# A change to a kernel

A Trainium2 kernel in raw Bass. Each change is traced through the code before it is run; then its result is given, and at the end why.

## The inputs

From the reference program:

~~~python
D_MODEL = 1024
BATCH = 1
SEQ = 256
DEPTH = 2
CTX_LEN = 256
GRID_W = 64
EPS = 1e-6
N_MOD = 6
HEAD_DIM = 64
ATTN_WIDTH = D_MODEL // 2
N_HEADS = ATTN_WIDTH // HEAD_DIM
N_KV_HEADS = 2
Q_PER_KV = N_HEADS // N_KV_HEADS
ROPE_THETA = 10000.0
ATTN_BLOCK = 128
SSD_WIDTH = D_MODEL - ATTN_WIDTH
SSD_HEAD_DIM = 64
SSD_HEADS = SSD_WIDTH // SSD_HEAD_DIM
SSD_GROUPS = 2
HEADS_PER_GROUP = SSD_HEADS // SSD_GROUPS
D_STATE = 128
CONV_WIDTH = 5
SSD_CHUNK = 128
D_FF = -(-8 * D_MODEL // (3 * 256)) * 256
Q_DIM = N_HEADS * HEAD_DIM
KV_DIM = N_KV_HEADS * HEAD_DIM
BC_DIM = SSD_GROUPS * D_STATE
XBC_DIM = SSD_WIDTH + 2 * BC_DIM
IN_DIM = Q_DIM + 2 * KV_DIM + SSD_WIDTH + XBC_DIM + SSD_HEADS
IN_SPLITS = (Q_DIM, Q_DIM + KV_DIM, Q_DIM + 2 * KV_DIM, Q_DIM + 2 * KV_DIM + SSD_WIDTH,
             Q_DIM + 2 * KV_DIM + SSD_WIDTH + XBC_DIM)
N_HEADS_2 = D_MODEL // HEAD_DIM
N_KV_HEADS_2 = 4
GROUP = N_HEADS_2 // N_KV_HEADS_2
RMS_EPS = 1e-6
NEG_INF = -1e30
def setup_inputs(seed=0):
    out = dict(first_inputs(seed))
    for name, value in second_inputs(seed + 1).items():
        if name != "x":
            out[name + "_2"] = value
    return out
def setup_inputs(seed=0):
    import zlib
    import numpy as np
    out = dict(_drawn_inputs(seed))
    spreads = {}
    factors = {'q_norm': 8.0,
     'k_norm': 8.0,
     'conv_b': 3.399,
     'd_skip': 2.742,
     'attn_gain_2': 3.714,
     'b_ada_2': 3.697,
     'kv_gain_2': 8.0,
     'b_kv_ada_2': 8.0,
     'cmp_pe_k_2': 5.642}
    for name, (base, spread) in spreads.items():
        noise = np.random.default_rng([zlib.crc32(name.encode()), seed]).standard_normal(out[name].shape)
        drawn = base * np.exp(spread * noise) if base else spread * noise
        out[name] = jnp.asarray(drawn.astype(out[name].dtype))
    for name, factor in factors.items():
        out[name] = (out[name] * factor).astype(out[name].dtype)
    return out
~~~

## The kernel

This version passes the check below. Parts that the changes do not touch are left out, as marked.

~~~python
import math
import numpy as np
import concourse.bass as bass
from concourse import mybir
F32 = mybir.dt.float32
I32 = mybir.dt.int32
U32 = mybir.dt.uint32
F32R = mybir.dt.float32r
ALU = mybir.AluOpType
ACT = mybir.ActivationFunctionType
AX = mybir.AxisListType.X
P = 128
# ... lines 13 to 20 left out
LAT, CTX = 0, 1
# ... lines 22 to 32 left out
class Engine:
    def __init__(self, nc, engine, name):
        self.e, self.sem, self.n, self.met = engine, nc.alloc_semaphore(name), 0, {}
    def now(self):
        return (self.sem, self.n)
    def wait(self, *marks):
        for sem, value in marks:
            if value > self.met.get(sem.name, 0):
                self.e.wait_ge(sem, value)
                self.met[sem.name] = value
    def op(self, f, *a, after=(), **k):
        self.wait(*after, self.now())
        return self.free(f, *a, **k)
    def put(self, f, *a, after=(), **k):
        self.wait(*after)
        return self.free(f, *a, **k)
    def free(self, f, *a, **k):
        f(*a, **k).then_inc(self.sem, 1)
        self.n += 1
        return self.now()
class Slot:
    def __init__(self, nc, name, ap):
        self.ap, self.sem, self.n, self.reader = ap, nc.alloc_semaphore(name), 0, None
def bc(ap, axis, n):
    shape = list(ap.shape)
    return ap.unsqueeze(axis).broadcast_to(shape[:axis] + [n] + shape[axis:])
def constants():
    p = np.arange(P)
    tri = (p[:, None] <= p[None, :]).astype(np.float32)
    c = {"ident": np.eye(P, dtype=np.float32), "ones": np.ones((P, P), np.float32)}
    c["tri"] = np.stack([tri, tri.T], 1)
# ... lines 64 to 70 left out
    c["inv"] = np.broadcast_to(inv.astype(np.float32), (P, 32)).copy()
# ... lines 72 to 77 left out
    c["iota"] = np.broadcast_to(np.arange(P, dtype=np.float32), (P, P)).copy()
# ... lines 79 to 81 left out
def build(nc, i, out):
    sp = Engine(nc, nc.sync, "s_sp")
    pe = Engine(nc, nc.tensor, "s_pe")
    ve = Engine(nc, nc.vector, "s_ve")
    ac = Engine(nc, nc.scalar, "s_ac")
# ... lines 87 to 120 left out
    psum = nc.alloc_psum_tensor("psum", [P, 8, 512], F32)
    bank_free = [[] for _ in range(8)]
    ccol = sb("ccol", [P, 3, KD])
    s_cond = nc.alloc_semaphore("s_cond")
# ... lines 125 to 127 left out
    s_x = nc.alloc_semaphore("s_x")
# ... lines 129 to 136 left out
    s_par, s_late = nc.alloc_semaphore("s_par"), nc.alloc_semaphore("s_late")
# ... lines 138 to 152 left out
    tri = const["tri"][:].rearrange("p (d i) -> p d i", d=2)
# ... lines 154 to 176 left out
    def ask_late_params():
# ... lines 178 to 180 left out
        for l in range(2):
            late_param(qkn[:, l, 0, :], i["q_norm"][l].partition_broadcast(P))
            late_param(qkn[:, l, 1, :], i["k_norm"][l].partition_broadcast(P))
            for d, way in enumerate(("fwd", "bwd")):
                late_param(dtp[:, l, 0, d, :], i["dt_bias_" + way][l].partition_broadcast(P))
                late_param(dtp[:, l, 1, d, :], i["a_log_" + way][l].partition_broadcast(P))
            late_param(dtp[:, l, 2, 0, :], i["d_skip"][l].partition_broadcast(P))
# ... lines 188 to 200 left out
    s_row = nc.alloc_semaphore("s_row")
# ... lines 202 to 206 left out
    def bank_for_pe(b):
        pe.wait(*bank_free[b])
        return psum[:, b, :]
    def read_by(b, *marks):
        bank_free[b] = list(marks)
    def keep_busy(b, n):
        bk = bank_for_pe(b)
        for _ in range(n):
            t.matmul(bk[:, 0:256], ident[:], bc(ident[:], 1, 2), start=True, stop=True)
# ... lines 216 to 224 left out
    def fetch(slot, *pairs):
        if slot.reader:
            sp.wait(slot.reader)
# ... lines 228 to 231 left out
    s_bias = [nc.alloc_semaphore(f"s_bias{u}") for u in range(2)]
    s_kept = [nc.alloc_semaphore(f"s_kept{u}") for u in range(2)]
# ... lines 234 to 240 left out
    for (name, w, b, nt, first, m, gs) in jobs:
        col_of[name] = sb("col_" + name, [P, len(gs), m, 2, KD])
        if nt == 3:
            row_of[name] = nc.dram_tensor("rows_" + name, (m, 6 * D), F32).ap()
# ... lines 245 to 247 left out
    FIRST, MB = 8, 7
    upto, last_dot = [5 * KD], []
    first_slots = [Slot(nc, f"s_first{u}", nc.alloc_sbuf_tensor_at(f"first{u}", [P, 2048], F32, offset=placed(c)))
                   for u, c in enumerate((25696, 20544, 22592, 14336))]
    def fetch_half(n):
        (name, w, b, nt, first, m, gs), j = mod_tiles[n // KD]
# ... lines 254 to 261 left out
        if slot.reader:
            sp.wait(slot.reader)
# ... lines 264 to 270 left out
    def load_bias(q):
        if q < len(mod_tiles):
            (name, w, b, nt, first, m, gs), j = mod_tiles[q]
            u = q % 2
            po.wait((s_kept[u], kept_n[u]), turned_out[u], *last_dot)
            for g in range(4):
                c0 = (4 * j + g) * 512
                nc.gpsimd.dma_start(stage[32 * g + first:32 * g + first + m, u, :], b[c0:c0 + 512].partition_broadcast(m)).then_inc(
                    s_bias[u], 16)
            bias_n[u] += 64
    def store_gates(q, summed):
        (name, w, b, nt, first, m, gs), j = mod_tiles[q]
        u = q % 2
        if nt == 3 and j > 0:
            po.wait(summed)
            for g in ((0, 1) if j == 1 else (2, 3)):
                c0 = (4 * j + g) * 512
                nc.gpsimd.dma_start(row_of[name][0:m, c0:c0 + 512], stage[32 * g + first:32 * g + first + m, u, :]).then_inc(
# ... lines 289 to 291 left out
    def modulations():
        load_bias(0)
        fresh = True
        for q, ((name, w, b, nt, first, m, gs), j) in enumerate(mod_tiles):
# ... lines 296 to 298 left out
            for k in range(KD):
# ... lines 300 to 303 left out
                if fresh:
                    pe.wait(*bank_free[MB])
# ... lines 306 to 313 left out
                if ends:
                    summed = ve.op(v.tensor_tensor, stage[:, u], stage[:, u], psum[:, MB, :], ALU.add,
                                   after=[pe.now(), (s_bias[u], bias_n[u])])
                    read_by(MB, summed)
                yield ("half", n)
            store_gates(q, summed)
            if q > 0:
                yield ("sum", q)
            pe.wait(summed, params)
# ... lines 323 to 329 left out
            for c, pair, which in {0: ((1, 0, 0), (0, 1, 0)), 1: ((1, 1, 1),), 2: ((0, 0, 1),)}[j]:
                for half in range(2):
                    part = slice(HD * half, HD * half + HD)
                    dst, src = col_of[name][part, which, :, c, :], cols[part, 2 * pair + half]
                    if c == 0:
                        ve.put(v.scalar_tensor_tensor, dst, src, 1.0, bc(gcol[part, gs[which], :], 1, m), ALU.add, ALU.mult,
# ... lines 336 to 365 left out
        bk = bank_for_pe(6)
# ... lines 367 to 370 left out
    def rotations():
# ... lines 372 to 376 left out
        posf = few[:, 0:NT]
# ... lines 378 to 381 left out
        ve.op(v.tensor_scalar, kk, kk, magic, None, ALU.subtract)
# ... lines 383 to 395 left out
    s_grow = [nc.alloc_semaphore(f"s_grow{u}") for u in range(2)]
# ... lines 397 to 411 left out
    def next_gate(u):
        if grow_of and len([1 for x_ in asked if x_[1] == u]) == 0:
# ... lines 414 to 417 left out
            nc.gpsimd.dma_start(grow[:, u, :], row_of[job][s, blk * D:(blk + 1) * D].partition_broadcast(P)).then_inc(s_grow[u], 16)
# ... lines 419 to 431 left out
        ac.op(a.activation, dst, m_, ACT.Sqrt, after=[ve.now()])
        ve.op(v.reciprocal, dst, dst, after=[ac.now()])
# ... lines 434 to 445 left out
    def low(lo, src, hi):
        return v.tensor_tensor(one_pass(lo), src, one_pass(hi), ALU.subtract)
# ... lines 448 to 459 left out
    fs = {n: nc.alloc_semaphore("s_f" + n) for n in names}
# ... lines 461 to 465 left out
    def hold(engine, sem, value):
        if not isinstance(value, int) or value > 0:
            engine.wait_ge(sem, value)
    def open_slots():
        ws, ds = [w_slots[(ring["w"] + u) % 2] for u in range(2)], [d_slots[(ring["d"] + u) % 2] for u in range(2)]
        for s in ws + ds:
            if s.reader:
                sp.wait(s.reader)
# ... lines 474 to 483 left out
    def at(name, start, n, plain=False):
        place = pool0 + 4 * start if plain else placed(start)
        buf = nc.alloc_sbuf_tensor_at(name, [P, n], F32, offset=place)
        views[buf.name] = nc.alloc_sbuf_tensor_at(name + "_r", [P, n], F32R, offset=place)
        return buf
# ... lines 489 to 494 left out
    TB = 4
# ... lines 496 to 500 left out
    kdup = at("kdup", 15104, 1024)[:].rearrange("p (t g a f) -> p t g a f", t=TB, g=2, a=2)
    qrot = at("qrot", 13312, 1024)[:].rearrange("p (t h f) -> p t h f", t=2, f=HD)
    xbcT = at("xbcT", 16384, 4160)[:].rearrange("p (b s q) -> p b s q", b=8, s=2)
    kvd = at("kvd", 20544, 1056)[:].rearrange("p (t n) -> p t n", t=TB)
    qd = at("qd", 21600, 2048)[:].rearrange("p (t n) -> p t n", t=TB)
    zs = at("zs", 23648, 2048)[:].rearrange("p (t n) -> p t n", t=TB)
    cacc = at("cacc", 23648, 1024)[:].rearrange("p (a s q) -> p a s q", a=2, s=2)
    qsq = at("qsq", 23648, 2048)[:]
    xtok = at("xtok", 25696, 2048)[:].rearrange("p (t n) -> p t n", t=TB)
    btok = at("btok", 27744, 1024)[:].rearrange("p (t n) -> p t n", t=TB)
    kT = at("kT", 28768, 1024)[:].rearrange("p (g q) -> p g q", g=2)
    dts = at("dts", 29792, 512)[:].rearrange("p (n d t h) -> p n d t h", n=8, d=2, t=TB)
    few = at("few", 30304, 128)[:]
    krot1 = at("krot1", 23648, 512)[:]
    kdup1 = at("kdup1", 21600, 1024)[:].rearrange("p (t g a f) -> p t g a f", t=TB, g=2, a=2)
    Pj = at("Pj", 0, 2048)[:].rearrange("p (a n) -> p a n", a=2)
    PTj = at("PTj", 2048, 2048)[:].rearrange("p (a n) -> p a n", a=2)
    dec = at("dec", 4096, 2048)[:].rearrange("p (d h q) -> p d h q", d=2, h=8)
# ... lines 519 to 523 left out
    ysq = at("ysq", 12800, 512)[:]
    smat = at("smat", 13312, 1024)[:].rearrange("p (t g q) -> p t g q", t=TB, g=2)
    qT = at("qT", 14336, 2048)[:].rearrange("p (t j q) -> p t j q", t=TB, j=4)
    osb = at("osb", 16384, 4096)[:].rearrange("p (t n) -> p t n", t=TB)
# ... lines 528 to 530 left out
        ac.op(a.activation, dst, m_, ACT.Sqrt, after=[ve.now()])
        ve.op(v.reciprocal, dst, dst, after=[ac.now()])
# ... lines 533 to 547 left out
    s_broad, s_dotrow = nc.alloc_semaphore("s_broad"), nc.alloc_semaphore("s_dotrow")
# ... lines 549 to 552 left out
    def broadcast_condition(src):
        po.wait(*turned_out, (s_kept[0], kept_n[0]), (s_kept[1], kept_n[1]), ve.now())
        nc.gpsimd.dma_start(cond, src.partition_broadcast(P)).then_inc(s_broad, 16)
# ... lines 556 to 561 left out
    def fetch_dot(limit):
        n = dot_asked[0]
        if n < limit:
            dot_asked[0] += 1
            slot = dot_slots[n % 2]
            sp.wait(slot.reader)
# ... lines 568 to 570 left out
    def dot(limit):
# ... lines 572 to 584 left out
        if k == KD - 1:
            gains_at = {"ada0": (4, 6), "kv": (8,), "ada1": (5, 7)}[name]
            summed = ve.op(v.tensor_tensor, column, column, dot_bias[:, n // KD, :], ALU.add)
            if which is None:
                po.wait(summed)
# ... lines 590 to 603 left out
        ve.op(v.reciprocal, dst, dst, after=[rooted])
# ... lines 605 to 607 left out
    def squares(tt, halves, scrap, done, which=(0, 1)):
        parts, marks = st[:, 18 + 8 * tt:20 + 8 * tt], []
        for h in which:
            marks.append(ac.put(a.activation, scrap(h), halves(h), ACT.Square, accum_out=parts[:, h:h + 1], after=[done[h]]))
        return marks
    def onward(s, tt, rows_, done, squared, gain, temp, sets, banks, ready, freed=(), t0=0, busy=0):
# ... lines 614 to 632 left out
        for h in range(2):
            hs = slice(h * 512, (h + 1) * 512)
            squared.append(ac.put(a.activation, temp[:, hs], x[:, s, tt, hs], ACT.Square, accum_out=parts[:, h:h + 1],
# ... lines 636 to 651 left out
        for which, hi, lo in sets:
            c_ = cols_for[which]
            lower(0)
            for half in range(2):
                b, engine = banks[half], (ve, ac)[half]
# ... lines 657 to 673 left out
                if which == sets[-1][0] or banks[0] == banks[1]:
                    read_by(b, engine.now())
                if hi is None:
                    ready.setdefault((which, t0 + tt), []).append(engine.now())
                else:
                    rounded = ac.put(a.activation, one_pass(hi[:, ks]), lo[:, ks], ACT.Copy, after=[engine.now()])
# ... lines 680 to 694 left out
    class Line:
# ... lines 696 to 705 left out
        def fetch_w(self, n):
# ... lines 707 to 710 left out
            if slot.reader:
                sp.wait(slot.reader)
# ... lines 713 to 720 left out
        def fetch_d(self, n):
# ... lines 722 to 724 left out
            if slot.reader:
                sp.wait(slot.reader)
# ... lines 727 to 784 left out
        def downs(self, n, tts, groups=range(4)):
            first, last = n % self.per == 0, n % self.per == self.per - 1
            pe.wait(self.d_low[n])
            for tt in tts:
                pe.wait(self.h_split[n, tt])
                q = slice(tt * P, (tt + 1) * P)
                for k, h in [(g // 2, g % 2) for g in groups]:
                    bk = psum[:, 2 * tt + h, :]
                    if first and k == 0:
                        pe.wait(*bank_free[2 * tt + h])
                    cols = slice(k * D + h * 512, k * D + (h + 1) * 512)
                    mm = products3(bk, lhT[:, n % 2, k, q], lhl[:, n % 2, k, q], self.d_hi(n)[:, cols], d_slots[n % 2].ap[:, cols],
                                   first and k == 0, last and k == 1)
                mm.then_inc(pe.sem, 1)
                pe.n += 1
                self.summed[n // self.per, tt] = pe.now()
# ... lines 801 to 803 left out
        def run(self, streams, side, fetch_next, split_next, last_chain, waiting=None, root_first=False):
            self.streams, self.summed = streams, {}
# ... lines 806 to 880 left out
            chains = [last_chain(0, self.summed[p_, 0])]
# ... lines 882 to 898 left out
            return chains[0], last_chain(1, self.summed[p_, 1])
    def norm_ahead(ask):
        ss = st[:, 0:4]
        for t4 in range(TB):
            ac.op(a.activation, xnb[:, t4 % 2], x_tile(t4), ACT.Square, accum_out=ss[:, t4:t4 + 1], after=[(s_x, 32)])
        known, turned = rstd_in(ss, st[:, 4:8], D), {}
        pe.wait(params)
        for t4 in range(TB):
# ... lines 907 to 943 left out
    def joint_in(l):
        w = i["w_in"][l].rearrange("(p k) n -> p k n", k=KD)
        first = 0 if l == 0 else 2
# ... lines 947 to 951 left out
        def fetch_tile(j):
# ... lines 953 to 957 left out
            if slot.reader:
                sp.wait(slot.reader)
# ... lines 960 to 1010 left out
        nq = 8 * (TB - first)
        q4 = qd[:, first:TB, :].rearrange("p t (h f) -> p t h f", f=HD)
        sq = qsq[:, 0:nq * HD]
        qss, qtmp = few[:, 0:nq], few[:, 32:32 + nq]
        def norm_q():
            ac.wait(*[qs[p_] for p_ in range(first, TB)], ve.now())
            squared = ac.op(a.activation, sq.rearrange("p (t n) -> p t n", n=512), qd[:, first:TB, :], ACT.Square)
            qs["reduced"] = ve.op(v.tensor_reduce, qss, sq.rearrange("p (h f) -> p h f", f=HD), AX, ALU.add, after=[squared])
            rstd_in(qss, qtmp, HD)
            ve.op(v.tensor_tensor, q4, q4, bc(qss.rearrange("p (t h) -> p t h", h=8), 3, HD), ALU.mult)
            ve.op(v.tensor_tensor, q4, q4, bc(bc(qkn[:, l, 0, :], 1, 8), 1, TB - first), ALU.mult)
        def turn_rope(d, o, heads):
            cos, sin = axial[:, :, 0, :], axial[:, :, 1, :]
            ve.op(v.tensor_tensor, o[:, :, :, 0:32], d[:, :, :, 32:64], bc(sin[:, :, 0:32], 2, heads), ALU.mult)
            ve.op(v.tensor_tensor, o[:, :, :, 32:64], d[:, :, :, 0:32], bc(sin[:, :, 32:64], 2, heads), ALU.mult)
            ve.op(v.tensor_tensor, d, d, bc(cos, 2, heads), ALU.mult)
            ve.op(v.tensor_tensor, d, d, o, ALU.add)
        def norm_k():
            k4 = kvd[:, :, 0:128].rearrange("p t (g f) -> p t g f", f=HD)
            krot, kdup = k_buffers
            sk = krot.rearrange("p (t g f) -> p t g f", t=TB, g=2)
            kss, ktmp = few[:, 64:72], few[:, 72:80]
            ve.op(v.tensor_tensor, sk, k4, k4, ALU.mult, after=[ks_[p_] for p_ in range(TB)] + [pe.now(), silu_of[6], silu_of[7]])
            ve.op(v.tensor_reduce, kss, krot.rearrange("p (n f) -> p n f", f=HD), AX, ALU.add)
            rstd_in(kss, ktmp, HD)
            ve.op(v.tensor_tensor, k4, k4, bc(kss.rearrange("p (t g) -> p t g", g=2), 3, HD), ALU.mult)
            ve.op(v.tensor_tensor, k4, k4, bc(bc(qkn[:, l, 1, :], 1, 2), 1, TB), ALU.mult)
# ... lines 1038 to 1040 left out
        def turn_k():
            for g in range(2):
                bk = bank_for_pe(4 + g)
                pe.wait(ks_["dup"])
                for t4 in range(TB):
# ... lines 1046 to 1048 left out
        def step_sizes():
            xx, e_, u_, ln, m_, dt, dtA, sp_ = (dts[:, n] for n in range(8))
            for d in range(2):
                ve.op(v.tensor_tensor, xx[:, d], kvd[:, :, 256:264], bc(dtp[:, l, 0, d, :], 1, TB), ALU.add,
                      after=[ks_[p_] for p_ in range(TB)])
# ... lines 1054 to 1058 left out
            ve.op(v.tensor_scalar, u_, u_, 1.0, None, ALU.subtract, after=[ac.now()])
# ... lines 1060 to 1067 left out
            for d in range(2):
                ve.op(v.tensor_tensor, dtA[:, d], dt[:, d], bc(dtp[:, l, 1, d, :], 1, TB), ALU.mult)
# ... lines 1070 to 1178 left out
        def product(j, p_):
# ... lines 1180 to 1188 left out
            if l == 1:
                for t4 in (range(TB) if j < 2 else (p_,)):
# ... lines 1191 to 1207 left out
        for n, j in enumerate(order):
            start = first if j in (Q_, Z_) else 0
            for p_ in range(start, TB):
# ... lines 1211 to 1213 left out
                if p_ == TB - 1:
# ... lines 1215 to 1220 left out
    smx = few[:, 0:8].rearrange("p (a m) -> p a m", a=2)
    smsum = few[:, 8:24].rearrange("p (a h) -> p a h", a=2)
    def turn_q(first):
        for t4 in range(first, TB):
# ... lines 1225 to 1231 left out
                read_by(b, ac.put(a.activation, qT[:, t4], bk.rearrange("p (j q) -> p j q", j=4), ACT.Copy, after=[turned]))
        pe.wait(ve.now(), ac.now())
    def attend(first, cat4, scan_over):
        units = [(t4, h0, T) for t4 in range(first, 2) for h0 in (0, 4)]
        units += [(t4, h0, 2 * T) for t4 in (2, 3) for h0 in (0, 2, 4, 6)]
        exp_of, turned, copied, pv_of, outs, ready = {}, {}, {}, {}, {}, {}
        def scores(u):
            t4, h0, nk = units[u]
            nj, g, buf = 512 // nk, h0 // 4, u % 2
            pe.wait(*bank_free[0], *bank_free[1])
            for jj in range(nj):
                for par_ in range(2):
                    rows_ = slice(HD * par_, HD * par_ + HD)
                    qk = pe.free(t.matmul, psum[:, par_, jj * nk:(jj + 1) * nk], qT[rows_, t4, h0 // 2 + jj, :],
                                 kT[rows_, g, 0:nk], start=True, stop=True)
            bk = psum[:, 0:2, :].rearrange("p b (j k) -> p (b j) k", k=nk)
            mx = smx[:, buf, 0:2 * nj]
            ve.put(v.tensor_reduce, mx, bk, AX, ALU.max, after=[qk] + ([exp_of[u - 2]] if u >= 2 else []))
            ready[u] = ve.op(v.tensor_scalar, mx, mx, -0.125, None, ALU.mult)
        def exponents(u):
            t4, h0, nk = units[u]
            nj, buf = 512 // nk, u % 2
            bk, mx = psum[:, 0:2, :].rearrange("p b (j k) -> p (b j) k", k=nk), smx[:, buf]
            ac.wait(ready[u], *([turned[u - 2]] if u >= 2 else []), *([outs[t4 - 2]] if t4 - 2 in outs else []))
            for m_ in range(2 * nj):
                par_, jj = divmod(m_, nj)
                h = h0 + 2 * jj + par_
                exp_of[u] = ac.put(a.activation, Pj[:, buf, m_ * nk:(m_ + 1) * nk], bk[:, m_, :], ACT.Exp,
                                   bias=mx[:, m_:m_ + 1], scale=0.125, accum_out=smsum[:, t4 % 2, h:h + 1])
            for b in range(2):
                read_by(b, exp_of[u])
        def turn(u, half):
            buf = u % 2
            b2 = 4 if half and scan_over else 2
            bk = bank_for_pe(b2)
            pe.wait(exp_of[u])
            for b in range(4):
                c0 = (4 * half + b) * P
                turned[u] = pe.free(t.transpose, bk[:, b * P:(b + 1) * P], Pj[:, buf, c0:c0 + P], ident[:])
            dst, free = PTj[:, buf, half * 512:(half + 1) * 512], [turned[u]] + ([pv_of[u - 2]] if u >= 2 else [])
            if half == 0:
                copied[u, half] = ac.put(a.activation, dst, bk, ACT.Copy, after=free)
            else:
                copied[u, half] = ve.put(v.tensor_copy, dst, bk, after=free)
            read_by(b2, copied[u, half])
        def values(u, half):
            t4, h0, nk = units[u]
            nj, g, buf, nb = 512 // nk, h0 // 4, u % 2, nk // P
            if h0 == 0 and half == 0:
                pe.wait(*bank_free[3])
            pe.wait(copied[u, half])
            for jj in range(nj):
                h, m_ = h0 + 2 * jj + half, half * nj + jj
                for kb in range(nb):
                    c0 = (m_ * nb + kb) * P
                    mm = t.matmul(psum[:, 3, h * HD:(h + 1) * HD], PTj[:, buf, c0:c0 + P],
                                  kvd[:, kb, 128 + g * HD:128 + (g + 1) * HD], start=(kb == 0), stop=(kb == nb - 1))
            if half == 0:
                return
            mm.then_inc(pe.sem, 1)
            pe.n += 1
            pv_of[u] = pe.now()
            if h0 + 2 * nj == 8:
                inv = smsum[:, t4 % 2]
                ve.put(v.reciprocal, inv, inv, after=[pv_of[u], exp_of[u]])
                outs[t4] = ve.op(v.tensor_tensor, cat4[:, t4, 0:512].rearrange("p (h f) -> p h f", f=HD),
                                 psum[:, 3, :].rearrange("p (h f) -> p h f", f=HD), bc(inv, 2, HD), ALU.mult)
                read_by(3, outs[t4])
        for u in range(len(units) + 1):
            if u < len(units):
                scores(u)
                yield
            if u >= 1:
                turn(u - 1, 0)
                yield
                turn(u - 1, 1)
            if u < len(units):
                exponents(u)
                yield
            if u >= 1:
# ... lines 1312 to 1317 stand in the diff
        flat = dts.rearrange("p n d t h -> p n (d t h)")
        acum, tot, ea, cd, dte, wde = (dts[:, n] for n in (0, 1, 2, 3, 4, 7))
        bk = bank_for_pe(6)
# ... lines 1321 to 1328 stand in the diff
                       dts[:, 0:2].rearrange("p n d t h -> p (n d t h)"), ACT.Exp)
        weighed = ve.put(v.tensor_tensor, wde, dt, dte, ALU.mult, after=[grown])
        for n in range(first // 2, 2):
            bk = bank_for_pe(4 + n)
            for m_ in range(4):
                tt, g = m_ // 2, m_ % 2
                c0 = 2 + tt * P
                scored = pe.free(t.matmul, bk[:, m_ * P:(m_ + 1) * P], xbcT[:, 4 + g, n, c0:c0 + P],
                                 xbcT[:, 6 + g, n, c0:c0 + P], start=True, stop=True)
            kept = ac.put(a.activation, smat[:, 2 * n:2 * n + 2], bk.rearrange("p (t g q) -> p t g q", t=2, g=2), ACT.Copy,
                          after=[scored])
            read_by(4 + n, kept)
        yield
        chain = [(0, 0), (1, 1), (0, 1), (1, 0), (0, 2), (1, 3)]
        after_ = {(0, 0): 1, (0, 1): 2, (0, 2): 3, (1, 1): 0, (1, 0): 3, (1, 3): 2}
        place = {(1, 0): 0, (0, 1): 1, (2, 0): 2, (3, 1): 3, (3, 0): 4, (2, 1): 5}
        used, state_there = {}, {}
        def heads(ap):
            return ap.rearrange("p (h f) -> p h f", f=HD)
        for n, (d, t4) in enumerate(chain):
            xb = xde[:, n % 2]
            ready = po.put(pl.tensor_tensor, heads(xb), heads(xtok[:, t4]), bc(wde[:, d, t4, :], 2, HD), ALU.mult,
                           after=[weighed] + ([used[n - 2]] if n >= 2 else []))
            b = 4 + n % 3
            bk = bank_for_pe(b)
            pe.wait(ready)
            for g in range(2):
                used[n] = pe.free(t.matmul, bk[:, g * 256:(g + 1) * 256], btok[:, t4, g * P:(g + 1) * P],
                                  xb[:, g * 256:(g + 1) * 256], start=True, stop=True)
            dst = hin[:, place[after_[d, t4], d]]
            if (t4, d) in place:
                ve.put(v.tensor_tensor, heads(dst), heads(hin[:, place[t4, d]]), bc(cd[:, d, t4, :], 2, HD), ALU.mult,
                       after=[grown, ve.now()])
                ve.op(v.tensor_tensor, dst, dst, bk, ALU.add, after=[used[n]])
            else:
                ve.put(v.tensor_copy, dst, bk, after=[used[n]])
            state_there[after_[d, t4], d] = ve.now()
            read_by(b, ve.now())
            yield
        masked, added = None, None
        for t4 in range(first, TB):
            s, c0 = t4 // 2, 2 + (t4 % 2) * P
            y = cat4[:, t4, 512:1024]
            for d in range(2):
                po.put(pl.tensor_tensor, smm[:, d], smat[:, t4], bc(tri[:, d, :], 1, 2), ALU.mult,
                       after=[kept] + ([masked] if masked else []))
            po.wait(*([used["y"]] if "y" in used else []))
            for d in range(2):
                po.put(pl.tensor_tensor, heads(xdt[:, d]), heads(xtok[:, t4]), bc(dt[:, d, t4, :], 2, HD), ALU.mult)
# ... lines 1378 to 1392 stand in the diff
                    ve.put(v.tensor_tensor, dec[:, 0].rearrange("p (g h) q -> p g h q", g=2),
                           dec[:, 0].rearrange("p (g h) q -> p g h q", g=2), bc(smm[:, 0], 2, 4), ALU.mult,
                           after=[decayed[0], fed])
                yield
            ways = [d for d in range(2) if (t4, d) in place]
            pe.wait(*bank_free[4], *bank_free[5])
            pe.wait(*(state_there[t4, d] for d in ways))
            for d in ways:
                for g in range(2):
                    carried = pe.free(t.matmul, psum[:, 4 + d, g * 256:(g + 1) * 256], xbcT[:, 6 + g, s, c0:c0 + P],
                                      hin[:, place[t4, d], g * 256:(g + 1) * 256], start=True, stop=True)
            d0, d1 = ways[0], ways[-1] + 1
            ve.put(v.tensor_tensor, th[:, d0:d1].rearrange("p d (h f) -> p d h f", f=HD),
                   psum[:, 4 + d0:4 + d1, :].rearrange("p d (h f) -> p d h f", f=HD), bc(ea[:, d0:d1, t4, :], 3, HD), ALU.mult,
                   after=[carried, grown] + ([added] if added else []))
            for b in (4, 5):
                read_by(b, ve.now())
            for d in ways:
                added = po.op(pl.tensor_tensor, y, y, th[:, d], ALU.add, after=[ve.now()])
            masked = ve.put(v.tensor_tensor, dec[:, 1].rearrange("p (g h) q -> p g h q", g=2),
                            dec[:, 1].rearrange("p (g h) q -> p g h q", g=2), bc(smm[:, 1], 2, 4), ALU.mult, after=[decayed[1]])
            yield
            o = bank_for_pe(6)
            pe.wait(masked, fed)
            for h in range(8):
                for d in range(2):
                    mm = t.matmul(o[:, h * HD:(h + 1) * HD], dec[:, d, h, :], xdt[:, d, h * HD:(h + 1) * HD],
                                  start=(d == 0), stop=(d == 1))
            mm.then_inc(pe.sem, 1)
            pe.n += 1
            used["y"] = pe.now()
# ... lines 1424 to 1430 stand in the diff
        rooted = ac.put(a.activation, root, lifted, ACT.Sqrt, after=[ve.now()])
        yield
        ve.op(v.reciprocal, root, root, after=[rooted])
        for _ in range(2):
            ve.op(v.tensor_tensor, lifted, lifted, root, ALU.mult)
        ve.op(v.tensor_scalar, lifted, lifted, -0.5, 1.5, ALU.mult, ALU.add)
        ve.op(v.tensor_tensor, root, root, lifted, ALU.mult)
        for t4 in range(first, TB):
            yield
            y = cat4[:, t4, 512:1024]
            ve.put(v.scalar_tensor_tensor, y, y, few[:, 24 + t4:25 + t4], ssdn[:], ALU.mult, ALU.mult,
                   after=[(s_row, rows[0]), ve.now()])
        yield
    def joint_mix(l):
        first = 0 if l == 0 else 2
        if l == 1:
            keep_busy(4, 8)
        meet4()
        keep = w_slots[(ring["w"] + 1) % 2]
        cat4 = keep.ap[:].rearrange("p (t n) -> p t n", t=TB)
        turn_q(first)
        scan_over = []
        halves = [attend(first, cat4, scan_over), scan(l, first, cat4)]
        fetched = joint_out_fetch(l, 0)
        n = 0
        while halves:
            for g in list(halves):
                if n % 3 == 2 and g is not halves[0]:
                    continue
                if next(g, "end") == "end":
                    halves.remove(g)
                    scan_over.append(g)
            n += 1
            fill(1.3 if l == 1 else 1)
        return cat4, keep, fetched
    def joint_out_fetch(l, j):
        w = i["w_out"][l].rearrange("(p k) n -> p k n", k=KD)
        slot = w_slot()
        late = w_late[w_slots.index(slot)]
        tile = slot.ap[:].rearrange("p (k n) -> p k n", k=KD)
        if slot.reader:
            sp.wait(slot.reader)
        for half, s in enumerate((slot, late)):
            ks = slice(4 * half, 4 * half + 4)
            nc.sync.dma_start(tile[:, ks, :], w[:, ks, j * 512:(j + 1) * 512]).then_inc(s.sem, 16)
            s.n += 16
        return slot, tile, [(slot.sem, slot.n), (late.sem, late.n)]
    def joint_out(l, cat4, keep, fetched, line, ready):
        first = 0 if l == 0 else 2
        w = i["w_out"][l].rearrange("(p k) n -> p k n", k=KD)
        free_first = sorted(d_slots, key=lambda s: s in slot_at.values())
        parts, landed = {0: [], 1: []}, {0: [], 1: []}
        def fetch_part(half):
            s = free_first[half]
            if s.reader:
                sp.wait(s.reader)
            part = s.ap[:].rearrange("p (k n) -> p k n", k=4)
            nc.sync.dma_start(part, w[:, 4 * half:4 * half + 4, 512:1024]).then_inc(s.sem, 16)
            s.n += 16
            parts[1].append(part)
            landed[1].append((s.sem, s.n))
        if free_first[0] not in slot_at.values():
            fetch_part(0)
        meet4()
        his = [whi[u][:].rearrange("p (k n) -> p k n", k=KD) for u in range(2)]
        slot0, tile0, landed0 = fetched
        parts[0], landed[0] = [tile0[:, 0:4], tile0[:, 4:8]], landed0
        w_low, cat_split, done = {}, {}, {}
        def high_part(j, half):
            ks = slice(4 * half, 4 * half + 4)
            return ac.put(a.activation, one_pass(his[j][:, ks]), parts[j][half], ACT.Copy, after=[landed[j][half]])
        def low_part(j, half, rounded):
            ks = slice(4 * half, 4 * half + 4)
            w_low[j, half] = ve.put(low, parts[j][half], parts[j][half], his[j][:, ks], after=[rounded])
        def split(j, half):
            low_part(j, half, high_part(j, half))
        def turn_cat(t4):
            for half in range(2):
                b = 4 + 2 * (t4 % 2) + half
                bk = bank_for_pe(b)
# ... lines 1511 to 1517 left out
        def piece(j, t4, between=None):
# ... lines 1519 to 1555 left out
        turn_cat(first)
        low_part(0, 1, rounded[1])
        turn_cat(first + 1)
# ... lines 1559 to 1561 left out
        for dst, src in ((prow[:, 0, :], "norm_mix_post"), (prow[:, 1, :], "norm_ffn_post")):
            sp.wait(ve.now(), ac.now())
            nc.sync.dma_start(dst, i[src][l].partition_broadcast(P)).then_inc(s_row, 16)
# ... lines 1565 to 1567 left out
        if l == 0:
# ... lines 1569 to 1590 left out
            for t4, chain in ((2, c0), (3, c1)):
                for j in range(2):
# ... lines 1593 to 1599 left out
                    squared[tt] = ac.op(a.activation, junk, psum[:, b, :], ACT.Square, accum_out=st[:, 50 + 2 * tt + j:51 + 2 * tt + j],
# ... lines 1601 to 1653 left out
    class Weights:
        def __init__(self, tiles, his, order, now=True, place=None, follows=None):
# ... lines 1656 to 1662 left out
        def fetch(self, j):
            w, c, n = self.tiles[j]
            halves, landed = thirds[self.place[j]], []
            for s in (halves[0][1], halves[1][1]) + ((w_slots[w_late.index(halves[1][1])],) if halves[1][1] in w_late else ()):
                if s.reader:
                    sp.wait(s.reader)
# ... lines 1669 to 1681 left out
        def split(self, j, free=(), halves=(0, 1)):
# ... lines 1683 to 1722 left out
    def rope_both(d, o, heads, after, tiles=slice(0, NT)):
        cos, sin = rope2[:, tiles, 0, :], rope2[:, tiles, 1, :]
        ve.op(v.tensor_tensor, o[:, :, :, 0:32], d[:, :, :, 32:64], bc(sin[:, :, 0:32], 2, heads), ALU.mult, after=after)
        ve.op(v.tensor_tensor, o[:, :, :, 32:64], d[:, :, :, 0:32], bc(sin[:, :, 32:64], 2, heads), ALU.mult)
        ve.op(v.tensor_tensor, d, d, bc(cos, 2, heads), ALU.mult)
        return ve.op(v.tensor_tensor, d, d, o, ALU.add)
    def pairs_T(src, dst, b, n, after):
        bk = bank_for_pe(b)
# ... lines 1731 to 1739 left out
    def attend2(units, qTp, kTd, vals, mask, finish, aside, wanted, tail, busy=None):
        exp_of, turned, copied, pv_of, outs, group, ready = {}, {}, {}, {}, {}, {}, {}
        def scores(u):
# ... lines 1743 to 1745 left out
            pe.wait(*bank_free[b0], *bank_free[b0 + 1], *wanted(u))
# ... lines 1747 to 1754 left out
            masked = ve.put(v.tensor_tensor, bk[:, :, k0:nk], bk[:, :, k0:nk], bc(bias[:, k0:nk], 1, m_), ALU.add,
# ... lines 1756 to 1762 left out
        def exponents(u):
# ... lines 1764 to 1768 left out
            for n in range(2 * nj):
                par_, jj = divmod(n, nj)
                h = h0 + 2 * jj + par_
                exp_of[u] = ac.put(a.activation, Pk[:, buf, n * nk:(n + 1) * nk], bk[:, n, :], ACT.Exp, bias=mx[:, n:n + 1],
                                   scale=0.125, accum_out=sums[:, h % 8:h % 8 + 1])
            for b in (b0, b0 + 1):
                read_by(b, exp_of[u])
        def turn(u, half):
# ... lines 1777 to 1783 left out
            copied[u, half] = ac.put(a.activation, dst, bk, ACT.Copy, after=free)
            read_by(2 + half, copied[u, half])
        def values(u):
            br, tt, h0, nk = units[u]
            nj, buf, nb = 512 // nk, u % 2, nk // P
            if h0 % 8 == 0:
                pe.wait(*bank_free[6])
            if u == busy:
                keep_busy(7, 2)
            pe.wait(copied[u, 0], copied[u, 1])
# ... lines 1794 to 1826 left out
    class OutProduct:
# ... lines 1828 to 1840 left out
        def run(self, weights, first, middle, second):
# ... lines 1842 to 1847 left out
            first((done, piece(1, 0)))
# ... lines 1849 to 1869 left out
    def sparse_attention(a_in, there, chains, orders, line, ready):
# ... lines 1871 to 1892 left out
        def index_scores(tt):
# ... lines 1894 to 1896 left out
            for r0 in range(0, 8, 2 * nj):
                u = got.setdefault("rounds", 0) % 2
                got["rounds"] += 1
                pe.wait(*bank_free[4], *bank_free[5], got["iq", tt], got["ik", tt])
# ... lines 1901 to 1905 left out
                lifted = ac.put(a.activation, rel[:, u], psum[:, 4:6, :].rearrange("p b n -> p (b n)"), ACT.Relu,
                                after=[qk, got["summed", u]] if ("summed", u) in got else [qk])
# ... lines 1908 to 1917 left out
                got["summed", u] = ve.now()
# ... lines 1919 to 1992 left out
        def finish(br, tt, h0, o, inv):
            finished[tt] = ve.op(v.tensor_tensor, cat[:, tt, h0 * HD:(h0 + 8) * HD].rearrange("p (h f) -> p h f", f=HD), o,
                                 bc(inv, 2, HD), ALU.mult)
# ... lines 1996 to 2018 left out
        def first(done):
# ... lines 2020 to 2033 left out
        return out.run(a_out[0], first, lambda: finish_off(chain[0]), second)
# ... lines 2035 to 2052 left out
    def native_attention(b_in, there, chains, orders):
# ... lines 2054 to 2161 left out
        def block_scores():
            ve.op(v.memset, pcf, 0.0)
            pe.wait(got["qT", 0], got["qT", 1], got["kc"], *bank_free[4], *bank_free[5])
# ... lines 2165 to 2170 left out
            for b in range(2):
                ve.op(v.tensor_tensor, of_bank[:, b, :, :, 0:NCMP], psum[:, 4 + b, 0:240].rearrange("p (t h n) -> p t h n", t=NT, h=8),
                      bc(cmpmask[:, :, 0, :], 2, 8), ALU.add, after=[scored])
                read_by(4 + b, ve.now())
            ve.op(v.tensor_reduce, cmx[:, 0], rows15, AX, ALU.max)
            ve.op(v.tensor_tensor, rows15, rows15, bc(cmx[:, 0], 2, NCMP), ALU.subtract)
            ac.op(a.activation, rows15, rows15, ACT.Exp, scale=0.125, after=[ve.now()])
            ve.op(v.tensor_reduce, cmx[:, 1], rows15, AX, ALU.add, after=[ac.now()])
            for b in range(2):
                part = of_bank[:, b, :, :, 0:NCMP]
                ve.op(v.tensor_tensor, part, part, bc(cmpmask[:, :, 1, :], 2, 8), ALU.mult)
# ... lines 2182 to 2184 left out
            got["weighed"] = ve.op(v.tensor_tensor, rows15, rows15, bc(cmx[:, 1], 2, NCMP), ALU.mult)
# ... lines 2186 to 2256 left out
        def finish(br, tt, h0, o, inv):
            ve.op(v.tensor_tensor, inv, inv, gcf[:, tt, 3 * h0 + 1 + br:3 * h0 + br + 23:3], ALU.mult)
            ve.op(v.tensor_tensor, bth.rearrange("p (h f) -> p h f", f=HD), o, bc(inv, 2, HD), ALU.mult)
# ... lines 2260 to 2284 left out
    def tail_of(ready, sets, gain, t0=0, rms=True):
        def last_chain(tt, summed):
            rows_ = psum[:, 2 * tt:2 * tt + 2, :].rearrange("p b n -> p (b n)")
            squared = squares(tt, lambda h: psum[:, 2 * tt + h, :], lambda h: ysb[:, tt, h * 512:(h + 1) * 512],
                              (summed, summed)) if rms else None
            return onward(LAT, tt, rows_, (summed, summed), squared, gain(), ysb[:, tt, :], sets(tt), (2 * tt, 2 * tt + 1), ready,
# ... lines 2291 to 2307 left out
    load_rows((ssdn[:], i["ssd_norm"][0].partition_broadcast(P)))
# ... lines 2309 to 2314 left out
    def beside_first():
# ... lines 2316 to 2324 left out
        nc.scalar.dma_start(ssdn[:], i["ssd_norm"][1].partition_broadcast(P)).then_inc(s_row, 16)
# ... lines 2326 to 2328 left out
        for tt in range(NT):
            for h in range(2):
                b, summed = 2 * tt + h, line.summed[0, tt]
                ac.put(a.activation, ysb[:, tt, h * 512:(h + 1) * 512], psum[:, b, :], ACT.Copy, after=[summed])
                ctx_squares[tt] = ac.op(a.activation, junk, psum[:, b, :], ACT.Square, accum_out=st[:, 50 + b:51 + b], after=[summed])
# ... lines 2334 to 2370 left out
    orders = [w_slots.index(line.slots[u]) for u in (1, 0)] + [2]
# ... lines 2372 to 2414 left out
    q_use = nc.alloc_semaphore("s_quse")
    ws, ds, ring4 = [], d_slots, []
    ring_there = [nc.alloc_semaphore(f"s_ring{u}") for u in range(4)]
# ... lines 2418 to 2422 left out
    def used(c, g):
# ... lines 2424 to 2438 left out
    def experts_slots(orders):
        ws.extend(w_slots[orders[u]] for u in (1, 0))
        ring4.extend([ws[0].ap[:], ws[1].ap[:], at("ring2", 38624, 4096)[:], at("ring3", 20192, 4096)[:]])
        sp.wait(ws[0].reader)
# ... lines 2443 to 2466 left out
    xf = [tuple(z.rearrange("p (k q) -> p k q", k=KD) for z in pair) for pair in xf]
# ... lines 2468 to 2470 left out
        bk = bank_for_pe(6 + tt)
# ... lines 2472 to 2489 left out
    def members(tt):
# ... lines 2491 to 2499 left out
        routed["apart", tt] = ve.op(v.tensor_tensor, top[:, 2:3], top[:, 1:2], top[:, 0:1], ALU.subtract)
    def exponential(tt):
        routed["exp", tt] = ac.put(a.activation, top[:, 3:4], top[:, 2:3], ACT.Exp, after=[routed["apart", tt]])
# ... lines 2503 to 2510 left out
    def count_members():
        bk, bt = bank_for_pe(6), bank_for_pe(7)
        pe.wait(routed["member", 0], routed["member", 1])
        pe.free(t.matmul, bk[:, 0:8], tri[:, 0, :], member[:, 0, :], start=True, stop=True)
        pe.free(t.matmul, bk[:, 8:16], ones[:], member[:, 0, :], start=True, stop=False)
        routed["counts"] = pe.free(t.matmul, bk[:, 8:16], tri[:, 0, :], member[:, 1, :], start=False, stop=True)
        pe.free(t.matmul, bt[:, 0:8], ones[:], member[:, 0, :], start=True, stop=False)
        routed["totals"] = pe.free(t.matmul, bt[:, 0:8], ones[:], member[:, 1, :], start=False, stop=True)
    def places():
# ... lines 2520 to 2522 left out
        ve.op(v.tensor_scalar, slot_of[:, 0, :, 0:8], slot_of[:, 0, :, 0:8], 1.0, None, ALU.subtract)
        return ve.now()
    def overflow():
        ve.op(v.tensor_reduce, cnt[:, 0:1], psum[:, 7, 0:8], AX, ALU.max, after=[routed["totals"]])
        read_by(7, ve.now())
        ve.op(v.tensor_scalar, slot_of[:, 1, :, 0:8], slot_of[:, 0, :, 0:8], float(P), None, ALU.subtract)
        routed["full"] = ve.op(v.tensor_scalar, full[:], cnt[:, 0:1], float(P), None, ALU.is_gt)
    def first_routed(done):
        load_rows((prow[:, 0, :], i["final_gain_2"].partition_broadcast(P)))
# ... lines 2532 to 2537 left out
        ve.put(v.memset, moe_y, 0.0, after=[pe.now()])
# ... lines 2539 to 2560 left out
    def load_second():
        sp.wait(ws[1].reader)
        load_block(1)
        sp.wait(ds[0].reader, ds[1].reader)
        load_block(2)
    def load_fourth():
        sp.wait(pe.now(), ve.now(), ac.now())
        load_block(3)
    for n in ("xh", "xl", "onehot", "xsum", "xte", "gated", "scat_t", "scat", "yexp", "back", "ysum"):
        fs[n] = nc.alloc_semaphore("s_m" + n)
# ... lines 2571 to 2575 left out
    s_start = nc.alloc_semaphore("s_start")
    nc.gpsimd.drain().then_inc(s_start, 1)
    def moe_first():
        v_low, v_h, v_tr, v_ev, v_one, v_gated, v_scat, v_sum, v_xl, v_yl = (
            nc.alloc_semaphore("s_qv" + n) for n in ("low", "h", "tr", "ev", "one", "gated", "scat", "sum", "xl", "yl"))
        a_high, a_silu, a_yexp, a_xh = (nc.alloc_semaphore("s_qa" + n) for n in ("high", "silu", "yexp", "xh"))
        p_tr, p_xsum, p_gt, p_back = (nc.alloc_semaphore("s_qp" + n) for n in ("tr", "xsum", "gt", "back"))
# ... lines 2583 to 2616 left out
        def gate_of(g):
            a.wait_ge(q_use, used(GATE, g))
# ... lines 2619 to 2621 left out
        def hidden(g):
            v.wait_ge(a_silu, g + 1)
            v.wait_ge(q_use, used(UP, g))
# ... lines 2625 to 2634 left out
        def split_h(g):
            v.wait_ge(p_tr, g + 1)
            if g >= 1:
                v.wait_ge(q_use, used(DOWN, g - 1))
# ... lines 2639 to 2668 left out
        def gather_rows(p, r):
# ... lines 2670 to 2673 left out
            else:
                pe.wait(*bank_free[bank])
# ... lines 2676 to 2689 left out
        def split_x_high(p, r):
            a.wait_ge(p_xsum, 4 * p + r + 1)
            if p > 0:
                a.wait_ge(q_use, used(UP, per * (2 * p - 1) - 1))
# ... lines 2694 to 2728 left out
        def rows_out(e):
# ... lines 2730 to 2732 left out
            for h in range(2):
                a.wait_ge(q_use, used(DOWN, per * (e + 1) - 1) - (1 - h if e == NEXP - 1 else 0))
                a.activation(one_pass(yhi[:, h * 512:(h + 1) * 512]), psum[:, h, :], ACT.Copy, scale=gslot).then_inc(a_yexp, 1)
        def rows_low(e):
            if e > 0:
                v.wait_ge(p_back, 4 * e)
            for h in range(2):
                v.wait_ge(a_yexp, 2 * e + h + 1)
                v.scalar_tensor_tensor(one_pass(ylo[h]), psum[:, h, :], gslot, one_pass(yhi[:, h * 512:(h + 1) * 512]), ALU.mult,
                                       ALU.subtract).then_inc(v_yl, 1)
# ... lines 2743 to 2844 left out
        def last_rows(h, tt):
# ... lines 2846 to 2849 left out
            summed = ve.op(v.tensor_tensor, x[:, LAT, tt, cols], x[:, LAT, tt, cols], ring4[0][:, part], ALU.add)
            ac.put(a.activation, ring4[1][:, part], x[:, LAT, tt, cols], ACT.Square, accum_out=st[:, 2 * tt + h:2 * tt + h + 1],
                   after=[summed])
# ... lines 2853 to 2907 left out
            def at(name, i_, plus):
                return e * steps + i_ + (base[name] + plus)
# ... lines 2910 to 3090 left out
    s_out, s_again = nc.alloc_semaphore("s_out"), nc.alloc_semaphore("s_again")
    ov = out[0].rearrange("(t p) d -> p t d", p=P)
    for tt in range(NT):
        sp.wait(routed["out", tt])
        nc.sync.dma_start(ov[:, tt, :], cat[:, tt, :]).then_inc(s_out, 16)
    with nc.If(overfull > 0):
# ... lines 3097 to 3107 left out
        for tt in range(NT):
            ss = st[:, tt:tt + 1]
            ac.op(a.activation, xn, x[:, LAT, tt, :], ACT.Square, accum_out=ss, after=[ve.now()])
            rstd(ss, D, 1)
            ve.op(v.scalar_tensor_tensor, cat[:, tt, :], x[:, LAT, tt, :], ss, prow[:, 0, :], ALU.mult, ALU.mult)
            sp.wait(ve.now())
# ... lines 3114 to 3124 left out
def kernel(**inputs):
# ... lines 3126 to 3133 left out
    for name in [n for n in NAMES if n not in ("w_ada_2", "w_kv_ada_2")] + ["w_dots"]:
        a = _np.ascontiguousarray(packed[name] if name in packed else inputs[name])
        arrays["in_" + name] = a
        args[name] = nc.dram_tensor("in_" + name, a.shape, _mybir.dt.from_np(a.dtype), kind="ExternalInput").ap()
    out = nc.dram_tensor("out", (1, T, D), F32, kind="ExternalOutput").ap()
# ... lines 3139 to 3141 left out
~~~

## The check

Each version is built for the chip and then run in the instruction-level simulator with its race detector on. The run must end, and the outputs must be finite and agree with the reference within bounds. A version can fail by a data race, a semaphore race, a deadlock, NaN or inf, wrong values, a read of memory that it has not written, or a refusal by the build. The simulator fills memory that was never written with NaN and refuses most reads of bytes that still belong to an earlier tile.

## Change 1, to the kernel above

~~~diff
--- before.py
+++ after.py
@@ -1312,6 +1312,10 @@
                 values(u - 1, 0)
                 values(u - 1, 1)
                 yield
+    spread = at("spread", 21600, 2048)[:].rearrange("p (d n) -> p d n", d=2)
+    acum_rows = [nc.dram_tensor(f"acum_rows{l}", (2, 32, P), F32).ap() for l in range(2)]
+    s_acum, s_spread = nc.alloc_semaphore("s_acum"), [nc.alloc_semaphore(f"s_spread{d}") for d in range(2)]
+    acum_n, spread_n = [0], [0, 0]
     def scan(l, first, cat4):
         pl = nc.gpsimd
         dt, dtA = dts[:, 5], dts[:, 6]
@@ -1321,8 +1325,24 @@
         for d in range(2):
             pe.free(t.matmul, bk[:, 32 * d:32 * d + 32], tri[:, d, :], flat[:, 6, 32 * d:32 * d + 32], start=True, stop=True)
         summed = pe.free(t.matmul, bk[:, 64:128], ones[:], flat[:, 6, :], start=True, stop=True)
+        for d in range(2):
+            across = pe.free(t.matmul, bk[0:32, P * (1 + d):P * (2 + d)], flat[:, 6, 32 * d:32 * d + 32], tri[:, d, :],
+                             start=True, stop=True)
         ve.put(v.tensor_copy, dts[:, 0:2].rearrange("p n d t h -> p (n d t h)"), bk[:, 0:128], after=[summed])
-        read_by(6, ve.now())
+        copied = ve.put(v.tensor_copy, ysq[0:32, 0:2 * P], bk[0:32, P:3 * P], after=[across])
+        read_by(6, copied)
+        sp.wait(copied)
+        nc.sync.dma_start(acum_rows[l].rearrange("d r i -> r d i"), ysq[0:32, 0:2 * P].rearrange("r (d i) -> r d i", d=2)).then_inc(
+            s_acum, 16)
+        acum_n[0] += 16
+        rows_there = (s_acum, acum_n[0])
+        def spread_rows(engine, queue, d, t4, *after):
+            engine.wait(rows_there, *after)
+            queue.dma_start(spread[:, d], acum_rows[l][d, 8 * t4:8 * t4 + 8, :].rearrange("h i -> (h i)").partition_broadcast(P)).then_inc(
+                s_spread[d], 16)
+            spread_n[d] += 16
+        for d in range(2):
+            spread_rows(sp, nc.sync, d, first, across)
         ve.op(v.tensor_tensor, dte, tot, acum, ALU.subtract)
         ac.put(a.activation, dte, dte, ACT.Exp, after=[ve.now()])
         grown = ac.put(a.activation, dts[:, 2:4].rearrange("p n d t h -> p (n d t h)"),
@@ -1378,15 +1398,10 @@
             fed = po.put(pl.tensor_tensor, heads(y), heads(xtok[:, t4]), bc(dtp[:, l, 2, 0, :], 2, HD), ALU.mult)
             decayed = {}
             for d in range(2):
-                pe.wait(*bank_free[4], *bank_free[5])
-                for h in range(8):
-                    spread = pe.free(t.matmul, psum[:, 4 + h // 4, (h % 4) * P:(h % 4 + 1) * P],
-                                     dtA[:, d, t4, h:h + 1].broadcast_to([P, P]), tri[:, d, :], start=True, stop=True)
-                pair = psum[:, 4:6, :].rearrange("p b (h q) -> p (b h) q", q=P)
-                ve.put(v.tensor_tensor, dec[:, d], pair, bc(acum[:, d, t4, :], 2, P), ALU.subtract,
-                       after=[spread] + ([used["y"]] if "y" in used else []))
-                for b in (4, 5):
-                    read_by(b, ve.now())
+                apart = ve.put(v.tensor_tensor, dec[:, d], spread[:, d].rearrange("p (h q) -> p h q", q=P), bc(acum[:, d, t4, :], 2, P),
+                               ALU.subtract, after=[(s_spread[d], spread_n[d])] + ([used["y"]] if "y" in used else []))
+                if t4 + 1 < TB:
+                    spread_rows(ac, nc.scalar, d, t4 + 1, apart)
                 ve.op(v.tensor_scalar, dec[:, d], dec[:, d], 0.0, None, ALU.min)
                 decayed[d] = ac.put(a.activation, dec[:, d], dec[:, d], ACT.Exp, after=[ve.now()])
                 if d == 1:
@@ -1424,7 +1439,7 @@
             ve.put(v.tensor_tensor, y, y, o, ALU.add, after=[used["y"], added])
             read_by(6, ve.now())
             ve.op(v.tensor_tensor, y, y, zs[:, t4, :], ALU.mult)
-            ac.op(a.activation, ysq, y, ACT.Square, accum_out=few[:, 24 + t4:25 + t4], after=[ve.now()])
+            ac.op(a.activation, ysq, y, ACT.Square, accum_out=few[:, 24 + t4:25 + t4], after=[ve.now(), rows_there])
             yield
         root, lifted = few[:, 24 + first:28], few[:, 28 + first:32]
         ve.op(v.tensor_scalar, lifted, root, 1.0 / 512, EPS, ALU.mult, ALU.add, after=[ac.now()])
~~~

### Trace

1. The hunks in order.
 - Hunk 1 adds `spread` at 21600 (2048 floats, `[P,2,1024]`), DRAM `acum_rows[l]` of shape (2,32,128), semaphores `s_acum` and `s_spread[0..1]`, and their counters.
 - Hunk 2, in `scan`: two more matmuls into bank 6, columns 128:384 of partitions 0:32; a copy of them to `ysq[0:32,0:256]`; a store to DRAM; two broadcast loads into `spread`.
 - Hunk 3 removes the eight matmuls per direction into banks 4 and 5 with their waits and `read_by`. The subtraction reads `spread`, and a refill is issued on the scalar queue.
 - Hunk 4 adds `rows_there` to the `ysq` Square.

2. Values. `flat = dts.rearrange("p n d t h -> p n (d t h)")` gives 64 columns per n, so `flat[:, 6, 32*d:32*d+32]` is `dtA` of direction d, row r = 8*t4+h. The new product is out[r,i] = sum over p of dtA[p,r]*tri[p,d,i]. The removed product had lhsT `dtA[:, d, t4, h:h+1].broadcast_to([P, P])` and rhs `tri[:, d, :]`, which is the same number on every partition. The load of rows 8*t4 to 8*t4+7 flattens to h*128+i, and the reader views it as `"p (h q) -> p h q"`. The numbers agree. K=128, M=32, N=128 into one bank is legal; the store goes from SBUF, not PSUM.

3. Does `spread` overwrite something live? 21600 to 23648 is exactly `qd`; `kdup1` is 21600 to 22624. `kvd` ends at 21600 and `zs` begins at 23648. `turn_q(first)` runs before the generators; its PE transposes precede `across`, and `spread_rows(sp, nc.sync, d, first, across)` waits on that PE mark. The Trainium skill says matmuls start and complete in program order, so `across` covers those transposes. After `turn_q`, attention uses `qT`, `kT` and `kvd`. This closes.

4. Is `ysq` a legal scratch? It is 12800 to 13312; `smat` begins at 13312. The allocations just below it are left out. The VE copy writes `ysq` after `across`, and the store waits `copied`. The first Square has `after=[ve.now(), rows_there]`, so the DMA has finished reading before ACT overwrites. This closes for the printed users.

5. DRAM and semaphores, l=0, first=0. The store takes `s_acum` to 16; both loads wait for 16 on SP. `s_spread[d]` reaches 16; `apart` at t4=0 waits for 16, and the refill on the scalar queue waits `rows_there, apart`. It makes 32, and t4=1 waits for 32. At t4=3 the wait is for 64 and `t4 + 1 < TB` stops refills. For l=1, first=2: `s_acum` 32, `acum_rows[1]`, `s_spread` 80 at t4=2 and 96 at t4=3. Two increments never overlap on one `s_spread[d]`: each refill is issued only after VE passed the previous wait. Each wait needs its full multiple of 16, which is what the Trainium skill demands for landed data. No semaphore race.

6. Deadlock? ACT waits on `apart`, emitted earlier; `apart` waits on an earlier DMA and an earlier `used["y"]`. SP waits `copied`, also earlier, and `joint_out_fetch` was issued before the generators ran. Every printed wait points backwards, so no cycle forms.

7. The removed block. Its waits on `bank_free[4]` and `bank_free[5]` reappear at `pe.wait(*bank_free[4], *bank_free[5])` before the carried matmuls. The state chain marks each bank by `read_by(b, ve.now())`. `dec[:, d]` is rewritten only after `used["y"]`; that PE product waited `masked`, which covers both directions. `acum` was written by VE and `ve.op(v.tensor_tensor, dte, tot, acum, ...)` waits for VE's own count. This closes.

8. Bank 6 around the new matmuls. PE order is: two matmuls into columns 0:64, `summed` into 64:128, then two `across` into 128:256 and 256:384, partitions 0:32. The first copy is `ve.put(v.tensor_copy, ..., bk[:, 0:128], after=[summed])`, on all partitions. Formerly `summed` was the last PE write there. Now PE runs on into the same bank with no wait, while VE may read from the moment `summed` is counted. Does anything hold either side? `pe.free` adds no wait. VE's wait for `across` belongs to the second copy, which is after the first. `read_by(6, copied)` protects only later users.

9. Do the disjoint columns save it? By bytes, 0:128 and 128:384 do not meet, so no value is spoiled through overlap. But partitions 0:32 of bank 6 are one bank and one quadrant for both accesses. The Trainium skill's PSUM page states that a TensorE write and a VectorE read on one bank × quadrant at once collide even at disjoint columns, raise an error, and that PSUM must be guarded by bank × quadrant, not by address.

10. Can timing hide it? `attend` yields after `scores(0)`, so VE has a reduction of 1024 PSUM elements and a small op queued before this copy, roughly 1.2 µs. PE's five short matmuls may finish within that time. An overlap in time is therefore not certain, but no instruction orders the two accesses. A detector that goes by order reports the pair; one that goes by bytes or by actual overlap might not.

11. Do the `start=True` flags spoil reads? They clear written-bits, not data, and each output here is a single matmul, so nothing accumulates across them. This closes.

12. Weighing. Values, counters, buffers and waits all close. The one thing left open is the first copy from bank 6, which waits `summed` while `across` writes that bank. It comes early in `scan(0)`, before any output depends on it. The forecast is a PSUM bank conflict between PE and VE on bank 6, with some chance that it goes unreported because columns are disjoint and VE is late.

Verdict before the run: it fails with a data race (chance of passing: 36 in 100).

### Result

The version failed with a data race.

~~~text
PsumBankConflict: PSUM bank conflict (core 0): DVE READ(psum) and the earlier PE WRITE(psum) both use PSUM bank 6, partitions 0-31, and nothing orders them: the earlier instruction is PE instruction #718 and engine DVE is only synchronized with PE instructions through #716.
Prior Instruction I-1674 :  PE Matmult out=[dt.float32@psum_set+3328:[[4096, 32], [1, 128]]] in=[dt.float32@c_tri_set+128:[[256, 128], [1, 128]], dt.float32@dts_134_set+416:[[512, 128], [1, 32]]] start_tensor_calc=True stop_tensor_calc=True tile_size=(128, 32) tile_position=(0, 0)  update:S[s_pe]++1
Current Instruction I-1676 : DVE TensorCopy wait:S[s_pe]>=178 out=[dt.float32@dts_134_set:[[512, 128], [1, 128]]] in=[dt.float32@psum_set+3072:[[4096, 128], [1, 128]]]  update:S[s_ve]++1
~~~

## Trying a fix

Steps 8 and 9 found this fault. PE #718 writes columns 256:384 of bank 6 (3328 = 3072 + 256), the `d=1` product behind `across`; the DVE copy waits only `s_pe>=178`, `summed`, PE #716. The copy must instead wait for `across`, which covers both new products.

~~~diff
--- before.py
+++ after.py
@@ -1329,5 +1329,5 @@
             across = pe.free(t.matmul, bk[0:32, P * (1 + d):P * (2 + d)], flat[:, 6, 32 * d:32 * d + 32], tri[:, d, :],
                              start=True, stop=True)
-        ve.put(v.tensor_copy, dts[:, 0:2].rearrange("p n d t h -> p (n d t h)"), bk[:, 0:128], after=[summed])
+        ve.put(v.tensor_copy, dts[:, 0:2].rearrange("p n d t h -> p (n d t h)"), bk[:, 0:128], after=[across])
         copied = ve.put(v.tensor_copy, ysq[0:32, 0:2 * P], bk[0:32, P:3 * P], after=[across])
         read_by(6, copied)
~~~

`across` is the last of the five PE products in bank 6, so both copies now start behind every write there, and `read_by(6, copied)` still holds back later PE users. The wait points to PE work already issued and needing nothing from this copy, so it adds no cycle. No buffer or count changes. What remains is a fault hidden behind this one: left-out users of `ysq` or `spread`, or the broadcast loads. The printed waits seem to cover them. Chance of passing: 84 in 100.

The patched version passed the check.

The pass confirms that waiting for `across` cures the fault: both copies from bank 6 are now ordered after all five products, and the rest of change 1 ran unaltered. It proves nothing for a chip, where the patched version was not run. What it gives up is the overlap of the first copy with the two added products, which is the very overlap at fault. Waiting for `across` is one way to order the pair, not the only one: PE could instead wait for the first copy before it issues the two added products.

## Why change 1 failed

The deciding rule, in the message and on the Trainium skill's PSUM page alike, is order by bank and 32-partition quadrant, not by address. In the kernel before the change, `summed` was the last PE write to bank 6 ahead of the first copy, and `read_by(6, ve.now())` held off later users.

A chip is exposed too. By that page, accesses that overlap in time raise `PSUM_COLLISION` and can return wrong data. Whether these two overlap on a chip is not run.

The trace in hindsight. Steps 8 and 9 decided it, and they hold. The result settles the doubt in step 10, "one that goes by bytes or by actual overlap might not": the checker goes by bank, partitions and recorded order.

Step 4 rested partly on left-out allocations below `ysq`. The patched version passed with the `spread`, `ysq` and DRAM traffic unchanged, so those doubts close for the simulator only. The pass also agrees with the counts of step 5. No second fault showed.

To carry over. When matmuls are added into a PSUM bank after the mark an existing reader waits on, check that the reader waits for the last of them that touches its bank and quadrant, or that they wait for the reader, even if the columns are disjoint.
